# A change to a kernel

A Trainium2 kernel in Tile. Each change is traced through the code before it is run; then its result is given, and at the end why.

## The inputs

From the reference program:

~~~python
D_MODEL = 1024
BATCH = 1
SEQ = 256
DEPTH = 2
F32 = jnp.float32
GRID_W = 64
CTX_LEN = 256
EPS = 1e-6
LRU_WIDTH = D_MODEL // 2
LRU_BLOCKS = 8
LRU_BLOCK = LRU_WIDTH // LRU_BLOCKS
LRU_C = 8.0
CONV_W = 4
CONV_PAD = (2, 1)
GLA_HEADS = 4
GLA_DK = 64
GLA_DV = 128
GLA_KEY = GLA_HEADS * GLA_DK
GLA_VAL = GLA_HEADS * GLA_DV
GLA_RANK = 16
GLA_TAU = 16.0
GLA_CHUNK = 64
MIX_WIDTH = LRU_WIDTH + GLA_VAL
EVEN_SPLITS = (LRU_WIDTH, LRU_WIDTH, GLA_KEY, GLA_KEY, GLA_VAL, GLA_VAL, GLA_RANK, GLA_RANK)
EVEN_IN = sum(EVEN_SPLITS)
ATT_HEADS = 8
KV_HEADS = 2
Q_PER_KV = ATT_HEADS // KV_HEADS
HEAD_DIM = 128
ROPE_THETA = 10000.0
Q_BLOCK = 128
QKV_SPLITS = (ATT_HEADS * HEAD_DIM, KV_HEADS * HEAD_DIM, KV_HEADS * HEAD_DIM)
QKV_WIDTH = sum(QKV_SPLITS)
N_GROUPS = 4
EXPERTS_PER_GROUP = 4
N_EXPERTS = N_GROUPS * EXPERTS_PER_GROUP
EXPERT_HIDDEN = 512
TOP_K = 2
kernel_name = "hybrid_rglru_gla_gqa_hmoe_dit"
~~~

The reference program's inputs, by name, type and shape:

~~~text
x: float32 [1, 256, 1024]
c: float32 [1, 1024]
ctx: float32 [1, 256, 1024]
c_ctx: float32 [1024]
norm1: float32 [2, 1024]
norm2: float32 [2, 1024]
w_ada: float32 [2, 1024, 6144]
b_ada: float32 [2, 6144]
ev_w_in: float32 [1, 1024, 2592]
ev_conv_w: float32 [1, 4, 512]
ev_conv_b: float32 [1, 512]
ev_lru_wa: float32 [1, 2, 8, 64, 64]
ev_lru_ba: float32 [1, 2, 512]
ev_lru_wi: float32 [1, 2, 8, 64, 64]
ev_lru_bi: float32 [1, 2, 512]
ev_lru_lam: float32 [1, 2, 512]
ev_gla_wg: float32 [1, 2, 16, 256]
ev_gla_bg: float32 [1, 2, 256]
ev_gla_norm: float32 [1, 128]
ev_w_out: float32 [1, 1024, 1024]
od_w_qkv: float32 [1, 1024, 1536]
od_q_norm: float32 [1, 128]
od_k_norm: float32 [1, 128]
od_w_o: float32 [1, 1024, 1024]
moe_wg: float32 [2, 1024, 4]
moe_bg: float32 [2, 4]
moe_we: float32 [2, 1024, 16]
moe_be: float32 [2, 16]
moe_w1: float32 [2, 16, 1024, 512]
moe_w3: float32 [2, 16, 1024, 512]
moe_w2: float32 [2, 16, 512, 1024]
~~~

## The kernel

This version passes the check below. Parts that the changes do not touch are left out, as marked.

~~~python
from contextlib import ExitStack
import numpy as np
import concourse.bass as bass
import concourse.tile as tile
from concourse import mybir
from concourse._compat import with_exitstack
from concourse.masks import make_identity
F32 = mybir.dt.float32
F32R = mybir.dt.float32r
BF16 = mybir.dt.bfloat16
I32 = mybir.dt.int32
AF = mybir.ActivationFunctionType
ALU = mybir.AluOpType
AX = mybir.AxisListType
PSUM = bass.MemoryType.PSUM
DRAM = bass.MemoryType.DRAM
P = 128
D = 1024
KD = D // P
# ... lines 20 to 25 stand in the diff
GELU_C = 0.7978845608028654
ADA_IN = (0, 0, 3, 3, 3, 3, 2, 2, 2, 2)
ADA_OUT = (0, 0)
FIRST = 0
BEH = 3
FH = 1
ADA_GAP = 24 - sum(ADA_IN) - sum(ADA_OUT)
LATE_T = 3
RO_LAG = 5
KA = 1
KA0 = 1
XH_AT = 3
# ... lines 38 to 47 left out
PIN = dict(pair='p', px='g')
# ... lines 49 to 67 left out
KKM = 1
# ... lines 69 to 86 left out
AT = 3
LATE = 0
N1_ACT = ()
XN_ACT = ()
XN_POOL = ()
LO_POOL = ()
KV_POOL = 0
N_V = 2
ZY = 1
LATER = 0
CAP = 1
X_POOL = ()
F_ORDER = (2, 3, 0, 1)
P_DVE = (0,)
FIN_HIGH = 0
# ... lines 102 to 108 stand in the diff
N_D4 = 8
X4 = 1
YB = 2
B1_ = 1
ATT_LAG = 2
N_ACC = 4
N_RAW = 4
N_SPLIT = 4
class Pinned:
    def __init__(self, tc, engine):
        self.tc, self.engine, self.on = tc, engine, False
    def __getattr__(self, name):
# ... lines 121 to 128 left out
def backbone(ctx, tc, I, out):
    nc = tc.nc
    act, dve, pool, pe, sp = (Pinned(tc, e) for e in (nc.scalar, nc.vector, nc.gpsimd, nc.tensor, nc.sync))
    def pin(where):
        names = PIN.get(where, "")
        for e, nm in ((act, "a"), (dve, "d"), (pool, "g"), (pe, "p"), (sp, "s")):
            e.on = nm in names
    const = ctx.enter_context(tc.tile_pool(name="const", bufs=1))
    rt = ctx.enter_context(tc.tile_pool(name="rt", bufs=1))
    raw_p = ctx.enter_context(tc.tile_pool(name="raw", bufs=N_RAW))
    split_p = ctx.enter_context(tc.tile_pool(name="split", bufs=N_SPLIT))
    acc_p = ctx.enter_context(tc.tile_pool(name="acc", bufs=N_ACC, space=PSUM))
    aux_p = ctx.enter_context(tc.tile_pool(name="aux", bufs=3, space=PSUM))
    ada_p = ctx.enter_context(tc.tile_pool(name="ada", bufs=1, space=PSUM))
    dram = ctx.enter_context(tc.tile_pool(name="dram", bufs=1, space=DRAM))
    def acc():
        return acc_p.tile([P, 512], F32, tag="acc", name="acc")
    def aux():
        return aux_p.tile([P, 512], F32, tag="aux", name="aux")
    order, where = [], {}
    slots = [(split_p, ("hi", "lo"))] * N_ADA + [(raw_p, "raw")] * N_RAW
    def plan(key, src):
        where[key] = len(order)
        order.append((key, src))
    def plan_unit(name, w, b):
        for h in range(2):
            plan((name, b, h), w[b, :, h * 2048:(h + 1) * 2048])
    def ada_src(l, j, k):
        return I["w_ada"][l].rearrange("(p k) n -> p k n", k=KD)[:, k, j * 2048:(j + 1) * 2048]
    loaded = {}
    state = {"next": 0, "turn": 0, "high": True, "cap": 10 ** 6, "behind": None, "hold": None, "one": None}
    class Pair:
# ... lines 161 to 165 left out
    def load(r, src):
        if isinstance(src, list):
            for n, x in enumerate(src):
                sp.dma_start(r[:, n * 512:(n + 1) * 512].rearrange("p (s n) -> p s n", s=2), x)
            return
        n = 1024 if state["next"] >= len(order) - CUT else 2048
        for c in range(0, 2048, n):
            sp.dma_start(r[:, c:c + n], src[:, c:c + n])
    def pump(end):
        while state["next"] < min(len(order), end, state["cap"]):
            k, src = order[state["next"]]
            state["turn"] %= len(slots)
# ... lines 178 to 183 stand in the diff
            elif len(tag) == 2:
                r = Pair(*(pl.tile([P, 1024], F32R, tag=t, name="raw").bitcast(F32) for t in tag))
                for n in range(2):
                    if isinstance(src, list):
                        load(r.tiles[n], src[2 * n:2 * n + 2])
                    else:
                        w = 512 if state["next"] >= len(order) - CUT2 else 1024
                        for c in range(0, 1024, w):
                            sp.dma_start(r.tiles[n][:, c:c + w], src[:, n * 1024 + c:n * 1024 + c + w])
            else:
                r = pl.tile([P, 2048], F32, tag=tag, name="raw")
                if state["behind"] is not None:
                    pool.tensor_copy(r[:, 0:1], state["behind"])
                load(r, src)
# ... lines 198 to 200 left out
    def feed(key):
        state["fed"] = where[key]
        pump(state["fed"] + len(slots))
        return loaded.pop(key)
    def less_slots(pl):
        state["turn"] = sum(p is not pl for p, _ in slots[:state["turn"]])
        slots[:] = [x for x in slots if x[0] is not pl]
    def more_slots(pl, n, tag="raw"):
# ... lines 209 to 212 left out
    def plan_ad0(n):
        w = I["w_ada"][0].rearrange("(p k) n -> p k n", k=KD)
        for h in range(2):
            plan(("ad0", n, h), [w[:, k, 0:2048].rearrange("p (s q n) -> p s q n", s=2, q=4)[:, :, n, :]
                                 for k in range(4 * h, 4 * h + 4)])
    plan_ad0(0)
    for n, b in enumerate((0, 1, 2, 3, 4)):
        for h in range(2):
            plan(("w_in", b, h), I["w_in"][b, :, h * 2048:(h + 1) * 2048])
            if n == 0:
                plan_ad0(1 + 2 * h)
            if n + h == 0:
                plan_ad0(2)
            for _ in range(ADA_IN[2 * n + h]):
                plan(("ada", *ada_left[0]), ada_src(*ada_left.pop(0)))
    for b in range(2):
        for h in (1, 0):
            plan(("w_out", b, h), I["w_out"][b, :, h * 2048:(h + 1) * 2048])
            for _ in range(ADA_OUT[1 - h] if b == 0 else 0):
                plan(("ada", *ada_left[0]), ada_src(*ada_left.pop(0)))
    def plan_ada(n):
        for a in ada_left[:n]:
# ... lines 235 to 259 stand in the diff
    plan_ada(KA0)
    plan_unit("w_qkv", I["w_qkv"], 2)
    plan_ada(KA)
    for b in range(2):
        plan_unit("w_qkv", I["w_qkv"], b)
        plan_ada(KQ)
    plan_ada(16 - KA0 - KA - 2 * KQ)
    for b in range(2):
        plan_unit("w_o", I["w_o"], b)
    def plan_pair(p, n, h):
        for o in range(2):
            if n < 2:
                w13(n, 1, 2 * p + o, h)
            else:
                w2_(1, 2 * p + o, h)
# ... lines 275 to 285 left out
    sp.dma_start(cv, I["cvec"])
    n1c = const.tile([P, 2, KD], F32, name="n1c")
    sp.dma_start(n1c, I["n1c"])
    b1c = const.tile([P, 2, KD], F32, name="b1c")
    sp.dma_start(b1c, I["b1c"])
    mod = [const.tile([P, 512], F32, name=f"mod{l}") for l in range(2)]
    sp.dma_start(mod[0], I["bada"][0])
# ... lines 293 to 295 left out
    act.activation(ce, cv, AF.Exp, scale=-1.0)
# ... lines 297 to 302 left out
    dve.tensor_reduce(sel, ident.rearrange("p (g e) -> p e g", g=4)[:, 0:20, :], axis=AX.X, op=ALU.add)
    half_neg = const.tile([P, 16], F32, name="half_neg")
    pool.memset(half_neg, -0.5)
    def rsqrt(dst, ssum, n, scale):
        v = const.tile([P, n], F32, tag="rs_v", name="rs_v", bufs=3)
        dve.tensor_scalar(v, ssum, scale, EPS, op0=ALU.mult, op1=ALU.add)
# ... lines 309 to 318 left out
            ada_ps["ps"] = ada_p.tile([P, 512], F32, tag="ada", name="ada")
        ps, b = ada_ps["ps"], 3 * l + j
# ... lines 321 to 354 left out
        ps = aux()
# ... lines 356 to 365 left out
        ps = aux()
# ... lines 367 to 412 left out
    def split(src, on_act=True):
        hi = split_p.tile([P, 1024], F32R, tag="hi", name="whi")
        lo = split_p.tile([P, 1024], F32R, tag="lo", name="wlo")
        with ExitStack() as high:
            if state["high"]:
                high.enter_context(tc.high_priority())
            if on_act:
                if state["one"] is None:
                    act.activation(hi, src, AF.Copy)
                else:
                    act.activation(hi, src, AF.Copy, scale=state["one"])
            else:
                dve.tensor_copy(hi, src)
            e = state["lo"]
            if los:
                e = pool if los.pop(0) == "1" else dve
            e.tensor_tensor(lo, src, hi.bitcast(F32), op=ALU.subtract)
        return hi, lo
    def high_if(x):
        return tc.high_priority() if x else ExitStack()
    def mm3(ps, a, b, first, last):
        pe.matmul(ps, a[0], b[0], start=first, stop=False)
        pe.matmul(ps, a[0], b[1], start=False, stop=False)
        pe.matmul(ps, a[1], b[0], start=False, stop=last)
# ... lines 437 to 445 left out
    def unit_cols(name, b, hT, done, tokens_still, tiles=range(4), halves=(0, 1), after=None, on_act=True,
                  by_tile=False):
        hh, hl = hT
        pss = {m: acc() for m in tiles}
        if by_tile:
            parts = []
            for h in halves:
                raw = feed((name, b, h))
# ... lines 454 to 465 left out
        for n, h in enumerate(halves):
            raw = feed((name, b, h))
            for q in range(2):
                wh, wl = split(raw[:, q * 1024:(q + 1) * 1024], on_act)
                for m in tiles:
                    for kk in range(2):
                        k = 4 * h + 2 * q + kk
                        first, last = n + q + kk == 0, n + q + kk == 3
# ... lines 474 to 503 left out
        ps, rows = aux(), tmp("rows")
# ... lines 505 to 537 left out
    def first_unit(hT, finish, done):
        hh, hl = hT
        pss = [acc() for _ in range(4)]
        todo = [lambda n=n, f=f: f(n) for n in range(1, 4) for f in (lambda n: ad0(n, 0), lambda n: ad0(n, 1), finish)]
        at = list(AD0)
# ... lines 543 to 546 left out
        for n in range(4):
            if n % 2 == 0:
                raw = feed(("w_in", 0, n // 2))
            state["lo"] = pool if LO_U0[n] == "1" else dve
            wh, wl = split(raw[:, n % 2 * 1024:(n % 2 + 1) * 1024])
# ... lines 552 to 567 left out
    iota = rt.tile([P, P], F32, name="iota")
    tid = rt.tile([P, 4], F32, name="tid")
    def load_router():
# ... lines 571 to 576 left out
        pool.affine_select(tri[:, 0, :], tri[:, 0, :], pattern=[[1, P]], compare_op=ALU.is_gt, fill=0.0,
                           base=0, channel_multiplier=-1)
# ... lines 579 to 613 left out
        for nm, m, c, b in (("A2", n2, 0, 3 * l + 2), ("B2", mod[l], 2, 3 * l + 1)):
# ... lines 615 to 622 left out
        ps = aux()
# ... lines 624 to 627 left out
        ps = aux()
# ... lines 629 to 638 left out
    def route(l, NT, tmp, stream, h2_of, router):
        R = Route()
        t0 = 4 - NT
        rw, cb, R.c2 = router
        pl = ada_p.tile([P, 512], F32, tag="ada", name="pl") if l else acc()
        lg = R.lg = rt.tile([P, NT, 20], F32, tag="lg", name="lg")
        R.h2 = {}
        rss = {}
        xts = {}
        R.rk = rt.tile([P, NT, 5, 4], F32, tag="rk", name="rk")
        R.Mf = rt.tile([P, NT, 4, 4], F32, tag="Mf", name="Mf")
        R.Mb = rt.tile([P, NT, NE], BF16, tag="Mb", name="Mb")
# ... lines 651 to 673 left out
        def logits(t, hf, part=None):
# ... lines 675 to 709 left out
        def scale(t):
            rss[t] = rt.tile([P, 1], F32, tag=f"r2{t}", name="r2")
            rsqrt_of(rss[t], ssq[:, t0 + t, 1:2], 1)
        def tile_(t, on_pool=False):
# ... lines 714 to 731 left out
            for n in range(2):
                a = tmp("xa2")
                if on_pool:
                    act.activation(a, x[:, n * 512:(n + 1) * 512], AF.Copy, scale=rss[t])
# ... lines 736 to 741 left out
        R.tile, R.logits, R.scale, R.halves_0 = tile_, both, scale, halves_0
        R.finish = lambda early=None: route_end(R, l, NT, early)
        return R
    def route_end(R, l, NT, early=None):
        NTK, lg = NT * P, R.lg
        def st(name, *shape):
            return rt.tile([P, NT, *shape], F32, tag=name, name=name)
        def bc(a, n=4):
            return a.to_broadcast([P, NT, n])
        pp = aux()
        for t in range(NT):
            for t2 in range(t + 1):
                pe.matmul(pp[:, t * NE:(t + 1) * NE], tri[:, int(t2 < t), :], R.Mb[:, t2, :],
                          start=(t2 == 0), stop=(t2 == t))
        for t in range(NT):
            pe.matmul(pp[:, 64:64 + NE], tri[:, 1, :], R.Mb[:, t, :], start=(t == 0), stop=(t == NT - 1))
        def weights():
            M = [st(f"M{k}", 4, 4) for k in range(2)]
            ek, tm = (rt.tile([P, 80], F32, tag=n, name=n)[:, 0:NT * NE].rearrange("p (t e) -> p t e", t=NT)
                      for n in ("ge", "gt"))
            g0 = R.rk[:, :, 0, :].unsqueeze(3).to_broadcast([P, NT, 4, 4])
            mk = [st(f"m{k}", 1) for k in range(2)]
            for k in range(2):
                for t in range(NT):
                    e_ = ek[:, t].rearrange("p (g e) -> p g e", g=4)
                    dve.tensor_scalar(e_, R.rk[:, t, 1:5, :], float(k), None, op0=ALU.is_equal)
                    dve.scalar_tensor_tensor(M[k][:, t], g0[:, t], 0.0, e_, op0=ALU.is_equal, op1=ALU.mult)
            M = [m.rearrange("p t g e -> p t (g e)") for m in M]
            for k in range(2):
                dve.tensor_tensor(tm, M[k], lg[:, :, 4:20], op=ALU.mult)
                dve.tensor_reduce(mk[k], tm, axis=AX.X, op=ALU.add)
            gm, ex, gs = st("gm", 1), st("ex", 4), st("gs", 1)
            dve.tensor_reduce(gm, lg[:, :, 0:4], axis=AX.X, op=ALU.max)
            dve.tensor_tensor(ex, lg[:, :, 0:4], bc(gm), op=ALU.subtract)
            act.activation(ex, ex, AF.Exp)
            dve.tensor_reduce(gs, ex, axis=AX.X, op=ALU.add)
            wq = [st(f"wq{k}", 1) for k in range(2)]
            m1, m2 = mk
            dve.tensor_tensor(m2, m2, m1, op=ALU.subtract)
            act.activation(m2, m2, AF.Exp)
            dve.scalar_tensor_tensor(gs, m2, 1.0, gs, op0=ALU.add, op1=ALU.mult)
# ... lines 783 to 826 stand in the diff
    def gather(l, dst, idx):
        n = h2d[l].shape[0]
        pool.indirect_dma_start(out=dst, out_offset=None, in_=h2d[l],
                                in_offset=bass.IndirectOffsetOnAxis(ap=idx, axis=0),
                                bounds_check=n - 1, oob_is_err=False)
    def scatter(l, idx, src):
        n = yd[l].shape[0]
        pool.indirect_dma_start(out=yd[l], out_offset=bass.IndirectOffsetOnAxis(ap=idx, axis=0),
                                in_=src, in_offset=None, bounds_check=n - 1, oob_is_err=False)
    def spare(l, wk, d4, e, jx, jw, nb=2, c2=None):
        ci = wk.tile([P, 2], I32, tag="ci", name="ci")
        cw = wk.tile([P, 1], F32, tag="cw", name="cw")
        dve.tensor_copy(ci[:, 0:1], jx[:, bass.ds(e, 1)])
        dve.tensor_copy(ci[:, 1:2], jx[:, bass.ds(e + NE, 1)])
        dve.tensor_copy(cw, jw[:, bass.ds(e, 1)])
        xg = d4("xgv")
        pool.memset(xg, 0.0)
        gather(l, xg, ci[:, 0:1])
        xT = d4("xTv")
        for hf in range(2):
            ps = aux()
            for kk in range(4):
                k = 4 * hf + kk
                pe.transpose(ps[:, kk * P:(kk + 1) * P], xg[:, k * P:(k + 1) * P], ident)
            if c2 is None:
                act.activation(xT[:, hf * 512:(hf + 1) * 512], ps, AF.Copy)
                continue
            for kk in range(4):
                k = 4 * hf + kk
                dve.tensor_scalar(xT[:, k * P:(k + 1) * P], ps[:, kk * P:(kk + 1) * P], c2["A2"][:, k, :],
                                  c2["B2"][:, k, :], op0=ALU.mult, op1=ALU.add)
        he = wk.tile([P, 4, P], F32, tag="he", name="hev", bufs=nb)
        for m in range(4):
            ps = aux()
            for n, w in enumerate((I["w1"], I["w3"])):
                wt = d4("wv")
                wv, src = wt.rearrange("p (k n) -> p k n", k=KD), w[l, bass.ds(e, 1)]
                if l:
                    src = src.rearrange("o (h p k) n -> h (o p) k n", h=2, k=4)
                    for h in range(2):
                        sp.dma_start(wv[:, 4 * h:4 * h + 4, :], src[h, :, :, m * P:(m + 1) * P])
                else:
                    src = src.rearrange("o (p k) n -> (o p) k n", k=KD)
                    sp.dma_start(wv, src[:, :, m * P:(m + 1) * P])
# ... lines 871 to 873 left out
            sl = wk.tile([P, 512], F32, tag="sl", name="slv", bufs=nb)
            act.activation(sl[:, 0:P], ps[:, 0:P], AF.Silu)
            dve.tensor_tensor(he[:, m, :], sl[:, 0:P], ps[:, P:2 * P], op=ALU.mult)
        ps = aux()
        for k in range(4):
            pe.transpose(ps[:, k * P:(k + 1) * P], he[:, k, :], ident)
        hT = wk.tile([P, 512], F32, tag="sl", name="hTv", bufs=nb)
        act.activation(hT, ps, AF.Copy)
        y = d4("yv")
        for m in range(4):
            wt = d4("wv")
            src = I["w2"][l, bass.ds(e, 1)].rearrange("o (k p) n -> (o p) k n", p=P)
# ... lines 886 to 892 left out
    for t in range(4):
        src = I["ctx"] if t < 2 else I["x"]
        sp.dma_start(xres[:, t, :], src[(t % 2) * P:(t % 2 + 1) * P, :])
    pa = ExitStack()
    hp = pa.enter_context(tc.tile_pool(name="hp", bufs=1))
# ... lines 898 to 904 left out
            return raw2_p.tile([P, 2048], F32, tag="raw", name=name).rearrange("p (m n) -> p m n", m=4)
# ... lines 906 to 915 left out
    sp4, nsp4, e_, w_, w2s, s_ = (hp.tile([P, 4, 2], F32, name=f"lam{n}") for n in range(6))
    act.activation(e_, lam, AF.Abs)
    act.activation(e_, e_, AF.Exp, scale=-1.0)
    dve.tensor_scalar(w_, e_, 2.0, None, op0=ALU.add)
    dve.reciprocal(w_, w_)
    dve.tensor_tensor(w_, w_, e_, op=ALU.mult)
    dve.tensor_tensor(w2s, w_, w_, op=ALU.mult)
# ... lines 923 to 926 left out
    dve.tensor_tensor(s_, s_, w_, op=ALU.mult)
    dve.tensor_scalar(w_, lam, -1.0, 0.0, op0=ALU.mult, op1=ALU.max)
    dve.scalar_tensor_tensor(s_, s_, 2.0, w_, op0=ALU.mult, op1=ALU.add)
# ... lines 930 to 955 left out
        act.activation(q, q, AF.Sqrt, scale=0.25)
# ... lines 957 to 1002 left out
    for kk in range(2):
        for c in range(4):
            k = 2 * c + kk
            hf = tmp("hf")
# ... lines 1007 to 1018 left out
    act.activation(az, az, AF.Exp, scale=-1.0)
# ... lines 1020 to 1032 left out
    for d in range(2):
        dd = slice(2 * d, 2 * d + 2)
        g4 = g[:, dd, :].rearrange("p n (c i) -> p (n c) i", i=CH)
        last = g4[:, :, CH - 1:CH] if d == 0 else g4[:, :, 0:1]
# ... lines 1037 to 1055 left out
        ps = aux()
# ... lines 1057 to 1060 left out
    for d in range(2):
        seq = list(range(8)) if d == 0 else [3, 2, 1, 0, 7, 6, 5, 4]
        for ct in range(2):
            n4 = 2 * d + ct
            dsb = [aux(), aux()]
            for c in seq[:-1]:
                pr, t = c % 2, c // 2
                row = slice(pr * CH, (pr + 1) * CH)
# ... lines 1069 to 1073 left out
            st = xres[:, n4, :].rearrange("p (c e) -> p c e", c=8)
            for n, c in enumerate(seq[:-1]):
                nx = seq[n + 1]
                ds = dsb[c % 2][:, (c // 2) * P:(c // 2 + 1) * P]
# ... lines 1078 to 1088 left out
        act.activation(th, ps, AF.Tanh, scale=0.5)
        dve.scalar_tensor_tensor(th, th, 1.0, ps, op0=ALU.add, op1=ALU.mult)
# ... lines 1091 to 1099 left out
    half = [slice(pr * CH, (pr + 1) * CH) for pr in range(2)]
    for tpr in range(2):
        at = {}
# ... lines 1103 to 1129 left out
        ps = [aux(), aux()]
# ... lines 1131 to 1175 left out
        dve.tensor_tensor(x3, x2, ps, op=ALU.mult)
        act.activation(x3, x3, AF.Tanh, scale=GELU_C)
        dve.scalar_tensor_tensor(x3, x3, 1.0, ps, op0=ALU.add, op1=ALU.mult)
# ... lines 1179 to 1181 left out
        ps = aux()
# ... lines 1183 to 1191 left out
    for t in range(4):
        src = I["ctx"] if t < 2 else I["x"]
        pool.dma_start(xres[:, t, :], src[(t % 2) * P:(t % 2 + 1) * P, :])
# ... lines 1195 to 1206 left out
    R = route(0, 4, tmp, lambda t: int(t < 2), h2_of, router)
    R.AB = AB
    for n in range(2):
        def add_res(t, ps, n=n):
            y = tmp("y")
            sl = slice(n * 512, (n + 1) * 512)
# ... lines 1213 to 1215 left out
            if n == 1:
                R.scale(t)
# ... lines 1218 to 1224 left out
        unit_cols("w_out", n, (mhi, mlo), add_res, True, halves=(1, 0), by_tile=(n == 1),
# ... lines 1226 to 1229 left out
        more_slots(split_p, N_SP0, ("hi", "lo"))
        less_slots(split_p)
    flush()
    for t in range(LATE_T, 4):
        R.tile(t, True)
    R.finish()
    pa.close()
    pm = ExitStack()
    xh_p = ctx.enter_context(tc.tile_pool(name="xh", bufs=2, reuse_waits="tile"))
    parts_p = pm.enter_context(tc.tile_pool(name="parts", bufs=N_PARTS, reuse_waits="tile"))
    wk = pm.enter_context(tc.tile_pool(name="wk", bufs=1, reuse_waits="tile"))
# ... lines 1241 to 1248 stand in the diff
    def rowt(name):
# ... lines 1250 to 1301 stand in the diff
            fetch_x(e)
    xgs0 = xgs[0]
    prep_x(0)
    prep_x(1)
    state["behind"] = (wgt[:, 0:1], xgs0[:, 0:1], xs[0][0][:, 0, 0:1].bitcast(F32), ident[:, 0:1])[BEH]
    more_slots(raw2_p, N_RAW2 - R_ST - R_YB)
    more_slots(parts_p, N_PARTS)
# ... lines 1309 to 1316 stand in the diff
    pin("m0")
    if LO0:
        state["lo"] = pool
    hidden(0, 0, 0)
    state["behind"] = None
    if LO0 < 2:
        state["lo"] = dve
    parts = {}
# ... lines 1325 to 1331 stand in the diff
                    pt = parts_p.tile([P, 2048], F32, tag="raw", name="pt")
                    parts[t] = fetch_moe(0, {"ya": pt[:, 0:D], "yb": pt[:, D:2 * D]}.get, t, 4)
                else:
                    parts[t] = fetch_moe(0, d4, t, 4)
    def add_parts():
        for t in F_ORDER:
            ya, yb = parts[t]
# ... lines 1339 to 1345 stand in the diff
        state["lo"] = dve
        state["high"] = True
        sl = wk.tile([P, 512], F32, tag="sl", name="sl")
        act.activation(sl, hs[e, 0], AF.Silu)
        hidden(e, 1, 0)
        get_parts(0, e)
        hidden(e, 1, 1)
        he = wk.tile([P, 4, P], F32, tag="he", name="he")
        with high_if(HE):
            dve.tensor_tensor(he.rearrange("q k p -> q p k"), sl.rearrange("q (p k) -> q p k", k=4),
                              hs[e, 1].rearrange("q (p k) -> q p k", k=4), op=ALU.mult)
# ... lines 1357 to 1417 stand in the diff
            (pool if (t, n) in X_POOL else dve).tensor_tensor(xres[:, t, sl], xres[:, t, sl], y, op=ALU.add)
            square(t, n, wk.tile([P, 512], F32, tag=("sl", "he")[n], name="jk"))
    A1, B1 = A1B1
    hs1 = [{}, {}]
    def norm1(s, tiles, xn_of, v_of):
        xn = {}
        for t in tiles:
            rs = rt.tile([P, 1], F32, tag=f"r1{t}", name="r1")
            rsqrt_of(rs, ssq[:, t, 1:2], 1)
            xn[t] = xn_of(t)
            if s in XN_ACT:
                act.activation(xn[t], xres[:, t, :], AF.Copy, scale=rs)
# ... lines 1430 to 1433 left out
        for k2 in range(0, KD, 2):
            ps = aux()
            for k in (k2, k2 + 1):
                for n, t in enumerate(tiles):
                    c = 256 * (k - k2) + n * P
                    pe.transpose(ps[:, c:c + P], xn[t][:, k * P:(k + 1) * P], ident)
            for k in (k2, k2 + 1):
                v = v_of()
                if s in N1_ACT:
                    act.activation(v, ps[:, 256 * (k - k2):256 * (k - k2) + 256], AF.Identity,
                                   scale=A1[:, k, s:s + 1], bias=B1[:, k, s:s + 1])
# ... lines 1445 to 1447 left out
                for n, t in enumerate(tiles):
                    hi, lo = (x[t][:, k, :] for x in hs1)
                    act.activation(hi, v[:, n * P:(n + 1) * P], AF.Copy)
                    (pool if (s, k % 2) in LO_POOL else dve).tensor_tensor(
                        lo, v[:, n * P:(n + 1) * P], hi.bitcast(F32), op=ALU.subtract)
# ... lines 1453 to 1459 left out
    if GATE:
        state["one"] = wk.tile([P, 512], F32, tag=("sl", "he")[GATE - 1], name="one")[:, 0:1]
        act.activation(state["one"], ones, AF.Copy)
    for t in range(2):
        for n in range(2):
            hs1[n][t] = xh_p.tile([P, KD, P], F32R, tag=("xh", "xl")[n], name="h1")
    norm1(1, (0, 1), lambda t: parts[t][0], lambda: wk.tile([P, 256], F32, tag="v", name="v", bufs=N_V))
# ... lines 1467 to 1483 left out
        h = raw3_p.tile([P, KD, 256], F32R, tag="raw", name="h1")
# ... lines 1485 to 1504 left out
        hs_ = hp1.tile([P, n], F32, tag="hs", name="hs", bufs=4)
# ... lines 1506 to 1532 left out
        return [pl.tile(shape, F32R, name=name + x) for x in "hl"]
    def put(dst, src, at=lambda x: x):
# ... lines 1535 to 1538 left out
    def mm(ps, a, b, first=True, last=True):
# ... lines 1540 to 1593 left out
    ohi = raw3_p.tile([P, KD, 256], F32R, tag="raw", name="ohi")
    olo = raw3_p.tile([P, KD, 256], F32R, tag="raw", name="olo")
# ... lines 1596 to 1598 left out
        ps = acc()
# ... lines 1600 to 1602 left out
        dve.tensor_reduce(mx, ps, axis=AX.X, op=ALU.max)
        dve.tensor_scalar(mx, mx, -SC, None, op0=ALU.mult)
        p = prob[h, t] = tmp1("p")
        act.activation(p, ps, AF.Exp, scale=SC, bias=mx, accum_out=sm)
# ... lines 1607 to 1648 left out
    h2_p = ctx.enter_context(tc.tile_pool(name="h2", bufs=1, side="right", reuse_waits="tile"))
# ... lines 1650 to 1660 left out
        def add_res1(t, ps, n=n):
# ... lines 1662 to 1679 left out
    HC, OH = P // 2, {}
    def one_hots(q):
        oh, es = h2_p.tile([P, 2, 4, HC], F32R, tag="oh", name="oh", bufs=1), slice(4 * q, 4 * q + 4)
# ... lines 1683 to 1696 left out
    def rowt1(name, left=[mod[0]]):
        return left.pop() if left else wk.tile([P, 512], F32, tag="g2", name=name)
# ... lines 1699 to 1702 left out
        dve.tensor_tensor(dst, R.M[k], R.wq[k].to_broadcast([P, 2, NE]), op=ALU.mult)
# ... lines 1704 to 1709 left out
    def gather_quad(q, k2, bank):
# ... lines 1711 to 1715 left out
        oh, ps = OH[q], bank()
# ... lines 1717 to 1727 left out
        ps, es = ada_p.tile([P, 512], F32, tag="ada", name="cT"), slice(2 * p, 2 * p + 2)
# ... lines 1729 to 1743 left out
    rv = nc.values_load(R.cnt[0:1, 0:1], min_val=0, max_val=2 * P)
    with tc.If(rv > HC):
        ws = ExitStack()
        wk = ws.enter_context(tc.tile_pool(name="wks", bufs=1, reuse_waits="tile"))
        wvs = [x4[0][1].rearrange("p k n -> p (k n)"), None]
        def d4b(name):
# ... lines 1750 to 1753 left out
            return wk.tile([P, D], F32, tag="d4", name=name, bufs=N_D4B)
# ... lines 1755 to 1763 left out
        for base in range(HC, 2 * P, P):
# ... lines 1765 to 1775 left out
    wk = pm.enter_context(tc.tile_pool(name="wk1", bufs=1, reuse_waits="tile"))
# ... lines 1777 to 1780 left out
    def half_of(p, n, h, between=None):
        if h == 0:
            hs2[p, n] = aux()
        raws = [feed((n, 1, 2 * p + o, h)) for o in range(2)]
        for kk in range(4):
# ... lines 1786 to 1793 left out
    for p in range(NE // 2):
# ... lines 1795 to 1802 left out
        sl, he = (wk.tile([P, 512], F32, tag="y", name=nm, bufs=4) for nm in ("sl", "he"))
# ... lines 1804 to 1822 left out
        py = [aux(), aux()]
        for h in range(2):
            raws = [feed((2, 1, 2 * p + o, h)) for o in range(2)]
            for i in range(4):
                n, kk = (i % 2, i // 2) if p >= NE // 2 - KKM else (i // 2, i % 2)
# ... lines 1828 to 1832 left out
        for n in range(2):
            yh, yl = (wk.tile([P, 512], F32R, tag="y", name=nm, bufs=4) for nm in ("yh", "yl"))
# ... lines 1835 to 1855 left out
def _layout(i):
# ... lines 1857 to 1874 left out
    def units(w, cols):
        w = w.reshape(KD, P, -1).transpose(1, 0, 2)
        return np.stack([w[:, :, c:c + 512].reshape(P, KD * 512) for c in cols])
# ... lines 1878 to 1902 left out
    for g, nm in enumerate(("ev_lru_wa", "ev_lru_wi")):
# ... lines 1904 to 1908 left out
    same = j // CH == q // CH
    f["gmask"] = np.stack([same & (j <= q), same & (j >= q)], axis=1).astype(np.int32)
    rw = np.zeros((2, P, KD, 20), np.float32)
    for nm, cs in (("moe_wg", slice(0, 4)), ("moe_we", slice(4, 20))):
# ... lines 1913 to 1936 left out
~~~

## The check

Each version is built for the chip and then run in the instruction-level simulator with its race detector on. The run must end, and the outputs must be finite and agree with the reference within bounds. A version can fail by a data race, a semaphore race, a deadlock, NaN or inf, wrong values, a read of memory that it has not written, or a refusal by the build. The simulator fills memory that was never written with NaN and refuses most reads of bytes that still belong to an earlier tile. Tile gives a tile its slot at its first write; tiles of one tag take their slots in the order in which the code first writes them, while other ready work may be reordered; a deadlock over slots is found when the kernel is built. The race detector takes semaphore waits and drains, with what follows from them, as order. Queue order serves between TensorE's matmuls and transposes, except in the row-tile case below; on another engine it does not order a compute instruction's write after an earlier compute instruction's read, whatever the distance. It also counts as data races, when nothing orders them, two engines on one PSUM bank and 32-partition quadrant, reads included; two matmuls from different row tiles of one tiling mode into one bank and quadrant; and two Pool instructions in which different Q7 cores both read or both write the same 16 partitions, the cores being counted from each operand's start partition. A wait on an engine's compute instruction covers its earlier compute instructions. Most reads of SBUF or PSUM bytes last written under another tensor's name are refused, padding included.

## Change 1, to the kernel above

~~~diff
--- before.py
+++ after.py
@@ -20,6 +20,9 @@
 NTOK = 512
 EPS = 1e-6
 NE = 16
+NU = 12
+BIG = 8
+SEQ = (0, 1, 8, 2, 3, 9, 4, 5, 10, 6, 7, 11)
 FAR = 16384.0
 HEADS = 4
 CH = 64
@@ -102,7 +105,7 @@
 GATE = 2
 ROWS_AT = 0
 AHEAD = 4
-LESS = 5
+LESS = 4
 HE = 1
 YH = 1
 N_LAST = 2
@@ -178,6 +181,8 @@
             pl, tag = slots[state["turn"]]
             if not tag and state["next"] - len(slots) >= state["fed"] - 1:
                 break
+            if callable(src):
+                src = src()
             if not tag:
                 r = pl
                 load(r, src)
@@ -235,25 +240,40 @@
             plan(("ada", *a), ada_src(*a))
         del ada_left[:n]
     plan_ada(ADA_GAP)
-    def w13(n, l, e, h):
+    def w13_src(n, l, e, h):
         w = I[("w1", "w3")[n]][l, e]
         if l:
-            plan((n, l, e, h), w.rearrange("(h p k) n -> h p (k n)", h=2, k=4)[h])
-            return
-        w = w.rearrange("(p k) n -> p (k n)", k=KD)
-        plan((n, l, e, h), w[:, h * 2048:(h + 1) * 2048])
+            return w.rearrange("(h p k) n -> h p (k n)", h=2, k=4)[h]
+        w = w.rearrange("(p k) n -> p (k n)" if isinstance(e, int) else "o (p k) n -> (o p) (k n)", k=KD)
+        return w[:, h * 2048:(h + 1) * 2048]
+    def w2_src(l, e, h):
+        w = I["w2"][l, e].rearrange("(p k) n -> p (k n)" if isinstance(e, int) else "o (p k) n -> (o p) (k n)", k=4)
+        return w[:, h * 2048:(h + 1) * 2048]
+    def w13(n, l, e, h):
+        plan((n, l, e, h), w13_src(n, l, e, h))
     def w2_(l, e, h):
-        w = I["w2"][l, e].rearrange("(p k) n -> p (k n)", k=4)
-        plan((2, l, e, h), w[:, h * 2048:(h + 1) * 2048])
+        plan((2, l, e, h), w2_src(l, e, h))
+    expert_at = {0: 0}
+    def ranks(u):
+        return (u,) if u < BIG else (u, u + 4)
+    def plan_unit0(i, n, h):
+        for o, r in enumerate(ranks(SEQ[i])):
+            if n < 2:
+                plan((n, 0, i, o, h), lambda r=r: w13_src(n, 0, expert_at[r], h))
+            else:
+                plan((2, 0, i, o, h), lambda r=r: w2_src(0, expert_at[r], h))
     mark = len(order)
-    w13(0, 0, 0, 0)
-    for e in range(NE):
+    state["cap"] = mark + 6
+    plan_unit0(0, 0, 0)
+    for i in range(NU):
         for n, h in ((0, 1), (1, 0), (1, 1)):
-            w13(n, 0, e, h)
-        if e + 1 < NE:
-            w13(0, 0, e + 1, 0)
+            plan_unit0(i, n, h)
+        if 0 < i < NU - 1:
+            plan_unit0(i + 1, 0, 0)
         for h in range(2):
-            w2_(0, e, h)
+            plan_unit0(i, 2, h)
+        if i == 0:
+            plan_unit0(1, 0, 0)
     if N_SP0:
         order[mark:mark + N_SP0 + 4 - FIRST] = order[mark + N_SP0:mark + N_SP0 + 4 - FIRST] + order[mark:mark + N_SP0]
         where.update((key, n) for n, (key, _) in enumerate(order))
@@ -783,44 +803,91 @@
             dve.reciprocal(wq[0], gs)
             dve.tensor_tensor(wq[1], m2, wq[0], op=ALU.mult)
             return M, wq
+        def units(counts):
+            cf, rank, cap = (rt.tile([P, NE], F32, tag=nm, name=nm) for nm in ("cf", "rank", "cap"))
+            R.unit, R.half = (rt.tile([P, NE], F32, name=nm) for nm in ("unit", "half"))
+            big = aux()[:, 0:NE * NE].rearrange("p (i j) -> p i j", i=NE)
+            dve.tensor_scalar(cf, iota[:, 0:NE], -1.0 / NE, None, op0=ALU.mult)
+            dve.memset(cf[:, 0:1], float(2 * NTOK))
+            dve.tensor_tensor(cf, counts, cf, op=ALU.add)
+            ci, cj = (cf.unsqueeze(d).to_broadcast([P, NE, NE]) for d in (2, 1))
+            dve.tensor_tensor(big, cj, ci, op=ALU.is_gt)
+            dve.tensor_reduce(rank, big, axis=AX.X, op=ALU.add)
+            dve.tensor_tensor(big, rank.unsqueeze(1).to_broadcast([P, NE, NE]),
+                              iota[:, 0:NE].unsqueeze(2).to_broadcast([P, NE, NE]), op=ALU.is_equal)
+            dve.tensor_tensor(big, big, iota[:, 0:NE].unsqueeze(1).to_broadcast([P, NE, NE]), op=ALU.mult)
+            dve.tensor_reduce(cf, big, axis=AX.X, op=ALU.add)
+            R.order = rt.tile([P, NE], I32, name="order")
+            dve.tensor_copy(R.order, cf)
+            dve.tensor_scalar(R.half, rank, float(BIG + 4), None, op0=ALU.is_ge)
+            dve.scalar_tensor_tensor(R.unit, R.half, -4.0, rank, op0=ALU.mult, op1=ALU.add)
+            dve.tensor_scalar(cap, rank, float(BIG), None, op0=ALU.is_ge)
+            dve.tensor_scalar(cap, cap, -float(P // 2), float(P), op0=ALU.mult, op1=ALU.add)
+            return cap
         R.pp = pp[:, 0:NT * NE].rearrange("p (t e) -> p t e", t=NT)
         if l:
             early(R)
+        cap = units(pp[:, 64:64 + NE]) if l == 0 else None
         M, wq = weights()
         pos = st("pos", NE)
         dve.tensor_copy(pos, pp[:, 0:NT * NE].rearrange("p (t e) -> p t e", t=NT))
         cnt = rt.tile([P, 1], F32, tag="cnt", name="cnt")
         R.cnt = rt.tile([P, 1], I32, tag="cnti", name="cnti")
-        dve.tensor_reduce(cnt, pp[:, 64:64 + NE], axis=AX.X, op=ALU.max)
+        if l:
+            dve.tensor_reduce(cnt, pp[:, 64:64 + NE], axis=AX.X, op=ALU.max)
+        else:
+            over = rt.tile([P, NE], F32, tag="cf", name="over")
+            dve.tensor_tensor(over, pp[:, 64:64 + NE], cap, op=ALU.subtract)
+            dve.tensor_reduce(cnt, over, axis=AX.X, op=ALU.max)
+            dve.tensor_scalar(cnt, cnt, 0.0, None, op0=ALU.max)
         dve.tensor_copy(R.cnt, cnt)
-        def prepare():
+        def prepare(to_units=False, room=None):
             tp_ = st("tp_", NE)
-            R.pk = [st(f"pk{k}", 1) for k in range(2)]
+            R.pk = [st(f"pk{k}" if room is None else f"pks{k}", 1) for k in range(2)]
             R.vals = []
+            at = pos
+            if l == 0:
+                at = R.Mf.rearrange("p t g e -> p t (g e)")
+                capb = cap.unsqueeze(1).to_broadcast([P, NT, NE])
+                if to_units:
+                    halfb = R.half.unsqueeze(1).to_broadcast([P, NT, NE])
+                    dve.tensor_tensor(at, pos, capb, op=ALU.is_ge)
+                    dve.scalar_tensor_tensor(at, at, FAR, pos, op0=ALU.mult, op1=ALU.add)
+                    dve.scalar_tensor_tensor(at, halfb, float(P // 2), at, op0=ALU.mult, op1=ALU.add)
+                else:
+                    dve.tensor_tensor(at, pos, capb, op=ALU.subtract)
+            n_ = NU if to_units else NE
             for k in range(2):
-                dve.tensor_tensor(tp_, M[k], pos, op=ALU.mult)
+                dve.tensor_tensor(tp_, M[k], at, op=ALU.mult)
                 dve.tensor_reduce(R.pk[k], tp_, axis=AX.X, op=ALU.add)
-                v = rt.tile([P, NT, 3, NE], F32, tag=f"vals{k}", name=f"vals{k}")
+                v = (room or (lambda n: rt.tile([P, NT, 3, n_], F32, tag=n, name=n)))(f"vals{k}")
                 row = rt.tile([P, NT], F32, tag=f"dst{k}", name=f"dst{k}")
                 dve.tensor_scalar(row, tid[:, 0:NT], float(k * NTK), None, op0=ALU.add)
-                for n, s in enumerate((tid[:, 0:NT], row, wq[k].rearrange("p t o -> p (t o)"))):
-                    dve.tensor_tensor(v[:, :, n, :], M[k], s.unsqueeze(2).to_broadcast([P, NT, NE]), op=ALU.mult)
+                m, w_ = M[k], (row, wq[k].rearrange("p t o -> p (t o)"), tid[:, 0:NT])
+                if to_units:
+                    m, uk = v[:, :, 0, :], st("uk", 1)
+                    dve.tensor_tensor(tp_, M[k], R.unit.unsqueeze(1).to_broadcast([P, NT, NE]), op=ALU.mult)
+                    dve.tensor_reduce(uk, tp_, axis=AX.X, op=ALU.add)
+                    dve.tensor_tensor(m, iota[:, 0:NU].unsqueeze(1).to_broadcast([P, NT, NU]),
+                                      uk.to_broadcast([P, NT, NU]), op=ALU.is_equal)
+                for n, x in zip((1, 2, 0), w_):
+                    dve.tensor_tensor(v[:, :, n, :], m, x.unsqueeze(2).to_broadcast([P, NT, n_]), op=ALU.mult)
                 R.vals.append(v)
         def tables(base, nm):
-            ps = aux()
+            ps, ne = aux(), R.vals[0].shape[3]
             for n in range(2 * NT):
                 t, k = n // 2, n % 2
                 oh = rt.tile([P, P], F32, tag="oh", name="oh", bufs=N_OH)
                 dve.tensor_scalar(oh, iota, float(base), R.pk[k][:, t, :], op0=ALU.add, op1=ALU.is_equal)
-                pe.matmul(ps[:, 0:48], oh, R.vals[k][:, t].rearrange("p a e -> p (a e)"),
+                pe.matmul(ps[:, 0:3 * ne], oh, R.vals[k][:, t].rearrange("p a e -> p (a e)"),
                           start=(n == 0), stop=(n == 2 * NT - 1))
-            w = rt.tile([P, NE], F32, tag=nm + "w", name=nm + "w")
-            ix = rt.tile([P, 2 * NE], I32, tag=nm + "i", name=nm + "i")
-            far = rt.tile([P, 2 * NE], F32, tag=nm + "f", name=nm + "f")
-            dve.tensor_scalar(far, ps[:, 0:32], 0.0, FAR, op0=ALU.is_equal, op1=ALU.mult)
-            dve.scalar_tensor_tensor(far, ps[:, 0:32], -1.0, far, op0=ALU.add, op1=ALU.add)
+            w = rt.tile([P, ne], F32, tag=nm + "w", name=nm + "w")
+            ix = rt.tile([P, 2 * ne], I32, tag=nm + "i", name=nm + "i")
+            far = rt.tile([P, 2 * ne], F32, tag=nm + "f", name=nm + "f")
+            dve.tensor_scalar(far, ps[:, 0:2 * ne], 0.0, FAR, op0=ALU.is_equal, op1=ALU.mult)
+            dve.scalar_tensor_tensor(far, ps[:, 0:2 * ne], -1.0, far, op0=ALU.add, op1=ALU.add)
             dve.tensor_copy(ix, far)
-            dve.tensor_copy(w, ps[:, 32:48])
+            dve.tensor_copy(w, ps[:, 2 * ne:3 * ne])
             return ix, w
         R.M, R.pos, R.wq, R.prepare, R.tables = M, pos, wq, prepare, tables
         return R
@@ -1241,8 +1308,17 @@
     def d4(name):
         return wk.tile([P, D], F32, tag="d4", name=name, bufs=N_D4)
     pin("tb")
-    R.prepare()
+    R.prepare(True)
+    slot_of = R.pk, R.vals
     ix, wgt = R.tables(0, "t0")
+    class Lazy(dict):
+        def __missing__(self, r):
+            v = nc.values_load(R.order[0:1, r:r + 1], engines=(mybir.EngineType.SP,), min_val=0, max_val=NE - 1,
+                               skip_runtime_bounds_check_because="a place among the experts")
+            self[r] = bass.ds(v, 1)
+            return self[r]
+    expert_at = Lazy(expert_at)
+    state["cap"] = 10 ** 6
     for f in state["hold"]:
         f()
     state["hold"] = None
@@ -1250,52 +1326,65 @@
         return wk.tile([P, 512], F32, tag="g2", name=name, bufs=4)
     xs, hs = {}, {}
     xgs = {}
-    def fetch_x(e):
-        if e < NE:
-            xg = xgs[e] = d4("xg")
-            if e < N_D4 - 2:
+    def fetch_x(i):
+        if i < NU:
+            xg = xgs[i] = d4("xg")
+            if i < N_D4 - 2:
                 pool.memset(xg, 0.0)
-            gather(0, xg, ix[:, e:e + 1])
-    def prep_x(e):
-        xg = xgs.pop(e)
-        xh = xh_p.tile([P, KD, P], F32R, tag="xh", name="xh")
-        xl = xh_p.tile([P, KD, P], F32R, tag="xl", name="xl")
+            gather(0, xg, ix[:, SEQ[i]:SEQ[i] + 1])
+    def prep_x(i):
+        xg = xgs.pop(i)
+        two = SEQ[i] >= BIG
+        xh = xh_p.tile([P, KD, P], F32 if two else F32R, tag="xh", name="xf" if two else "xh")
+        xl = None if two else xh_p.tile([P, KD, P], F32R, tag="xl", name="xl")
         for hf in range(2):
             ps = aux()
             for kk in range(4):
                 k = 4 * hf + kk
                 pe.transpose(ps[:, kk * P:(kk + 1) * P], xg[:, k * P:(k + 1) * P], ident)
-            a, b = (x[:, 4 * hf:4 * hf + 4, :].rearrange("p k n -> p (k n)") for x in (xh, xl))
+            a = xh[:, 4 * hf:4 * hf + 4, :].rearrange("p k n -> p (k n)")
             act.activation(a, ps, AF.Copy)
-            dve.tensor_tensor(b, ps, a.bitcast(F32), op=ALU.subtract)
-        xs[e] = xh, xl
-    def hidden(e, n, h):
+            if not two:
+                b = xl[:, 4 * hf:4 * hf + 4, :].rearrange("p k n -> p (k n)")
+                dve.tensor_tensor(b, ps, a.bitcast(F32), op=ALU.subtract)
+        xs[i] = xh, xl
+    def halves(ps, lhsT, raws, sl, first, last):
+        for o in range(2):
+            c = slice(o * (P // 2), (o + 1) * (P // 2))
+            pe.matmul(ps[c, :], lhsT[:, c], raws[o][:, sl], start=first, stop=last)
+    def hidden(i, n, h):
         if h == 0:
-            hs[e, n] = acc()
-        raw = feed((n, 0, e, h))
-        xh, xl = xs[e]
+            hs[i, n] = acc()
+        xh, xl = xs[i]
+        raws = [feed((n, 0, i, o, h)) for o in range(len(ranks(SEQ[i])))]
+        if len(raws) == 2:
+            for kk in range(4):
+                k = 4 * h + kk
+                halves(hs[i, n], xh[:, k, :], raws, slice(kk * 512, (kk + 1) * 512), k == 0, k == KD - 1)
+            return
         for q in range(2):
-            wh, wl = split(raw[:, q * 1024:(q + 1) * 1024])
+            wh, wl = split(raws[0][:, q * 1024:(q + 1) * 1024])
             for kk in range(2):
                 k = 4 * h + 2 * q + kk
-                mm3(hs[e, n], (xh[:, k, :], xl[:, k, :]), [x[:, kk * 512:(kk + 1) * 512] for x in (wh, wl)],
+                mm3(hs[i, n], (xh[:, k, :], xl[:, k, :]), [x[:, kk * 512:(kk + 1) * 512] for x in (wh, wl)],
                     k == 0, k == KD - 1)
     state["high"] = False
     back = [wk.tile([P, 512], F32R, name=f"back{n}") for n in range(N_LAST)]
     last_y = {}
-    def last_tokens(e):
-        v = [rt.tile([P, 4, 1], F32, tag=f"lt{n}", name="lt") for n in range(2)]
-        le = slice(e, e + 1)
-        m0, m1 = (m[:, :, le] for m in R.M)
-        dve.tensor_tensor(v[0], m0, m1, op=ALU.add)
-        dve.scalar_tensor_tensor(v[1], R.pos[:, :, le], 1.0, v[0], op0=ALU.add, op1=ALU.mult)
-        dve.tensor_scalar(v[1], v[1], -1.0, None, op0=ALU.add)
+    def last_tokens(i):
+        u = slice(SEQ[i], SEQ[i] + 1)
+        v = [rt.tile([P, 4, 1], F32, tag=f"lt{k}", name="lt") for k in range(2)]
+        for k in range(2):
+            dve.tensor_scalar(v[k], slot_of[0][k], 1.0, None, op0=ALU.add)
+            dve.scalar_tensor_tensor(v[k], slot_of[1][k][:, :, 0, u], 0.0, v[k], op0=ALU.is_gt, op1=ALU.mult)
+            dve.tensor_scalar(v[k], v[k], -1.0, None, op0=ALU.add)
         ps = aux()
         for t in range(4):
             ow = rt.tile([P, P], F32, tag="oh", name="ow", bufs=N_OH)
-            dve.tensor_scalar(ow, iota, v[1][:, t, :], None, op0=ALU.is_equal)
+            dve.tensor_scalar(ow, iota, v[0][:, t, :], None, op0=ALU.is_equal)
+            dve.scalar_tensor_tensor(ow, iota, v[1][:, t, :], ow, op0=ALU.is_equal, op1=ALU.add)
             pe.transpose(ps[:, t * P:(t + 1) * P], ow, ident)
-        act.activation(back[e - NE], ps, AF.Copy)
+        act.activation(back[i - NU], ps, AF.Copy)
     pin("px")
     for e in range(2):
         with high_if(FH):
@@ -1309,8 +1398,10 @@
     if BH < 1:
         state["behind"] = None
     rv = nc.values_load(R.cnt[0:1, 0:1], min_val=0, max_val=NTOK)
-    with tc.If(rv > P):
-        for base in range(P, NTOK, P):
+    with tc.If(rv > 0):
+        vals = d4("vals").rearrange("p (k n) -> p k n", k=2)[:, :, 0:12 * NE]
+        R.prepare(room=lambda n: vals[:, int(n[-1]), :].rearrange("p (t a e) -> p t a e", t=4, a=3))
+        for base in range(0, NTOK - P // 2, P):
             jx, jw = R.tables(base, "tv")
             with tc.For_i(0, NE, 1) as e:
                 spare(0, wk, d4, e, jx, jw, 1)
@@ -1325,7 +1416,7 @@
     if CAP:
         state["cap"] = where["w_qkv", 2, 0] + CAP - 1 - KA0
     def get_parts(at, e):
-        if at == AT and e == NE - N_LAST + LATER:
+        if at == AT and e == NU - N_LAST + LATER:
             state["cap"] = len(order)
             for t in F_ORDER:
                 if t < N_PARTS:
@@ -1339,7 +1430,8 @@
             (dve if t in P_DVE else pool).tensor_tensor(ya, ya, yb, op=ALU.add)
     for e in range(2, AHEAD):
         fetch_x(e)
-    for e in range(NE):
+    for e in range(NU):
+        two = SEQ[e] >= BIG
         if AHEAD > 2:
             fetch_x(e + AHEAD)
         hidden(e, 0, 1)
@@ -1357,61 +1449,72 @@
         ps = aux()
         for k in range(4):
             pe.transpose(ps[:, k * P:(k + 1) * P], he[:, k, :], ident)
-        hh = wk.tile([P, 512], F32R, tag="hh", name="hh")
-        hl = wk.tile([P, 512], F32R, tag="hl", name="hl")
+        hh = wk.tile([P, 512], F32 if two else F32R, tag="hh", name="hf" if two else "hh")
+        if not two:
+            hl = wk.tile([P, 512], F32R, tag="hl", name="hl")
         with high_if(HE):
             act.activation(hh, ps, AF.Copy)
-            dve.tensor_tensor(hl, ps, hh.bitcast(F32), op=ALU.subtract)
+            if not two:
+                dve.tensor_tensor(hl, ps, hh.bitcast(F32), op=ALU.subtract)
         get_parts(1, e)
-        if e + 1 < NE:
+        if 0 < e < NU - 1:
             hidden(e + 1, 0, 0)
         get_parts(2, e)
         py = [acc(), acc()]
         for h in range(2):
-            raw = feed((2, 0, e, h))
+            raws = [feed((2, 0, e, o, h)) for o in range(1 + two)]
+            if two:
+                for n in range(2):
+                    for kk in range(2):
+                        k = 2 * h + kk
+                        halves(py[n], hh[:, k * P:(k + 1) * P], raws,
+                               slice(kk * D + n * 512, kk * D + (n + 1) * 512), k == 0, k == 3)
+                continue
             for q in range(2):
-                wh, wl = split(raw[:, q * 1024:(q + 1) * 1024])
+                wh, wl = split(raws[0][:, q * 1024:(q + 1) * 1024])
                 k = 2 * h + q
                 ks = slice(k * P, (k + 1) * P)
                 for n in range(2):
                     ws = slice(n * 512, (n + 1) * 512)
                     mm3(py[n], (hh[:, ks], hl[:, ks]), (wh[:, ws], wl[:, ws]), k == 0, k == 3)
+        if e == 0:
+            hidden(1, 0, 0)
         get_parts(3, e)
-        if e + 2 < NE:
+        if e + 2 < NU:
             if AHEAD == 2:
                 fetch_x(e + 2)
             prep_x(e + 2)
-        if e == NE - LESS:
+        if e == NU - LESS:
             less_slots(parts_p)
         if e == 2:
             A1B1 = ada_cols(1)
             for n in range(N_LAST):
-                last_tokens(NE - 1 - n)
+                last_tokens(NU - 1 - n)
         if e == 4:
             g2 = [rows_pe(rowt, i, 2, mod[0], 2) for i in range(2)]
-        if e >= NE - N_LAST:
+        if e >= NU - N_LAST:
             yh, yl = last_y[e] = [wk.tile([P, D], F32R, tag="d4", name="yl", bufs=N_D4) for _ in range(2)]
             for n in range(2):
                 sl = slice(n * 512, (n + 1) * 512)
-                act.activation(yh[:, sl], py[n], AF.Copy, scale=wgt[:, e:e + 1])
-                dve.scalar_tensor_tensor(yl[:, sl], py[n], wgt[:, e:e + 1], yh[:, sl].bitcast(F32),
+                act.activation(yh[:, sl], py[n], AF.Copy, scale=wgt[:, SEQ[e]:SEQ[e] + 1])
+                dve.scalar_tensor_tensor(yl[:, sl], py[n], wgt[:, SEQ[e]:SEQ[e] + 1], yh[:, sl].bitcast(F32),
                                          op0=ALU.mult, op1=ALU.subtract)
-            if e == NE - 1 - (not LATE) * (N_LAST - 1):
+            if e == NU - 1 - (not LATE) * (N_LAST - 1):
                 get_parts(4, e)
                 add_parts()
         else:
             y = d4("y")
             for n in range(2):
-                act.activation(y[:, n * 512:(n + 1) * 512], py[n], AF.Copy, scale=wgt[:, e:e + 1])
-            scatter(0, ix[:, NE + e:NE + e + 1], y)
+                act.activation(y[:, n * 512:(n + 1) * 512], py[n], AF.Copy, scale=wgt[:, SEQ[e]:SEQ[e] + 1])
+            scatter(0, ix[:, NU + SEQ[e]:NU + SEQ[e] + 1], y)
     def finish_moe(t):
         for n in range(2):
             sl = slice(n * 512, (n + 1) * 512)
             ps = (acc, aux)[n]()
-            for e in range(NE - N_LAST, NE):
+            for e in range(NU - N_LAST, NU):
                 for k in range(2):
-                    pe.matmul(ps, back[e - NE][:, t * P:(t + 1) * P], last_y[e][k][:, sl],
-                              start=(e + k == NE - N_LAST), stop=(e + k == NE))
+                    pe.matmul(ps, back[e - NU][:, t * P:(t + 1) * P], last_y[e][k][:, sl],
+                              start=(e + k == NU - N_LAST), stop=(e + k == NU))
             y = parts[t][0][:, sl]
             dve.tensor_tensor(y, ps, y, op=ALU.add)
             dve.tensor_tensor(y, y, g2[int(t < 2)][n], op=ALU.mult)
~~~

### Trace

1. The diff, hunk by hunk.
- Constants: `NU = 12`, `BIG = 8`, `SEQ`; `LESS` 5 to 4.
- `pump`: a callable `src` is resolved at load time.
- Plan: layer-0 keys become `(n, 0, i, o, h)`, two loads per paired unit, source via `expert_at`; `cap = mark + 6`.
- `route_end`: new `units` (tags `cf`, `rank`, `cap`; `unit`, `half`, `order`; one `aux` tile `big`); `cnt` from `over`; `prepare` writes `at` into `R.Mf`; value columns reordered; `tables` sized by `ne`.
- After `pin("tb")`: `slot_of`, `Lazy` with `values_load` on SP.
- `fetch_x`, `prep_x`, `halves`, `hidden`, `last_tokens`: `ix[:, SEQ[i]]`, fp32 tiles under tags `xh`, `hh`, matmuls into `ps[0:64]` and `ps[64:128]`.
- The `If`: `rv > 0`, `prepare(room=...)` in a `d4` tile.
- Main loop and `finish_moe`: `NU` for `NE`.

2. `units`, PSUM operands. `big` is 256 fp32 columns of one `aux` bank. `tensor_tensor(big, cj, ci)` has two SBUF inputs; `tensor_tensor(big, big, iota...)` and `tensor_tensor(cf, counts, cf)` have one PSUM input each. The Trainium skill, PSUM — Partial Sum Buffer, says a VectorE instruction may take at most one tensor input from PSUM and must write 4-byte elements there; both hold, every write being fp32. `pp` and `big` take two of the three `aux` slots, and every reader of `big` stands inside `units`, so it is released before `tables`.

3. Ranking by hand. `cf` column j is `counts[j] - j/16`; column 0 is `counts[0] + 1024`. `pp[:, 64:80]` is `tri[:, 1, :]` against `R.Mb`, the same totals on each partition if that mask is all ones; its fill lines are left out. Counts are integers and `j/16 < 1`, so no ties. `ci` = `cf.unsqueeze(2)` is `cf[i]`, `cj` is `cf[j]`; `big[i, j] = cf[j] > cf[i]`, the sum over j is the descending rank, expert 0 gets rank 0, matching `expert_at = {0: 0}`. Then `big[i, j] = (rank[j] == i) * j`, so `order[i]` is the expert of rank i. This takes `iota[:, j] = j`; `tables` uses `iota + base` as slot number, and the fill is left out.

4. Units and capacity. Rank 5: half 0, unit 5, cap 128. Rank 8: half 0, unit 8, cap 64. Rank 12: half 1, unit 8, cap 64. Rank 15: unit 11. `ranks(8) = (8, 12)`, so `o = 0` is the weight for slots 0..63 and `o = 1` for 64..127, as `halves` slices `c`.

5. Is tag `cf` a slot cycle? `over` takes tag `cf` (bufs 1); the last reader of `cf` is `tensor_copy(R.order, cf)`, earlier on VectorE and dependent on nothing later. `cap` has its own tag and lives into the `If`.

6. `at` in `R.Mf`: shape `[P, 4, 4, 4]` viewed `[P, 4, 16]`, same tile, written before read in `prepare`. `at = (pos >= cap) * FAR + pos + 64 * half`. An overflow token gets 16384 or more and matches no `iota`. Other readers of `R.Mf` are in lines left out.

7. Column order. The old code put `tid, row, wq` in columns 0, 1, 2. The new `zip((1, 2, 0), (row, wq, tid))` gives the same layout, and writes column 0 last, which matters because `m` is `v[:, :, 0, :]`. With `ne = 12`: `ix[:, 0:12]` gather, `ix[:, 12:24]` scatter, `ps[:, 24:36]` weights. `scatter` uses `NU + SEQ[e]`, at most 12 + 7 = 19 for e = 0..9. `tid` starts at 1, as the `-1.0` in `far` implies, so `is_gt 0.0` in `last_tokens` marks membership.

8. Plan against `feed`. Plan for i = 0: (0,0,0), (0,0,1), (0,1,0), (0,1,1), w2 h0, w2 h1, then unit 1. Code for e = 0: `hidden(0,0,0)`, `(0,0,1)`, `(0,1,0)`, `(0,1,1)`, two w2 feeds, then `if e == 0: hidden(1, 0, 0)`. For e = 1..10 `hidden(e+1,0,0)` precedes w2 in both; e = 11 has none in either. The six entries below `mark + 6` all use rank 0, so nothing resolved before `Lazy` asks for a missing key; the lambdas read `expert_at` through the closure, which sees the rebinding. The value of `N_SP0` and parts of phase A are left out.

9. Slots for paired loads. Two `feed` calls precede any matmul. The second pumps to `w + 1 + len(slots)`, exclusive, so entry `w + len(slots)` is traced before the readers of entry w. With Tile's own slot rings that load waits on SP for the release; matmuls need only w and w+1, both queued earlier, so no cycle. For fixed buffers (`not tag`) the break `next - len(slots) >= fed - 1` fires: `w >= (w + 1) - 1`. The buffer of w is not overwritten early.

10. `halves` and PSUM. Outputs start at partitions 0 and 64, M = 64, K = 128, N = 512: column tiles, not row tiles. The same PSUM page says `first_mm` clears a bank only on the quadrants written and groups in different quadrants are independent; `o = 0` writes quadrants 0, 1 and `o = 1` quadrants 2, 3, each with its own `start` at k = 0. All 128 partitions of `hs` and `py` are written before Silu or the copy reads. Both operands are fp32: `xh`/`hh` are F32 for paired units, and `raw` tiles are F32. A `Pair` slot sliced at `kk * 512` or `kk * D + n * 512` stays inside one 1024 half; its class body is left out. For w2, `k = 2h + kk`, column `kk * D + n * 512`, equals the old `q * 1024 + ws`.

11. Tags `xh`, `xl` (bufs 2). SEQ gives paired units at i = 2, 5, 8, 11. `prep_x(e + 2)` comes after all readers of `xs[e]`; `xl` is simply allocated less often. `acc`: e = 0 holds two `hs`, two `py`; `hs[1,0]` takes the slot freed by the Silu, already past.

12. Last units, i = 10 (unit 7) and i = 11 (unit 11). `back[i - NU]` is index -2, -1 with `N_LAST = 2`. Both k terms are summed; a token whose two experts are ranks 11 and 15 has distinct slots. An overflow token has `pk >= FAR`, no match. `slot_of` keeps `pk0`, `vals0`; the `If` uses `pks` tags and `room`, so they survive. `stop` at `e + k == 12` is e = 11, k = 1.

13. The `If`. `vals[:, k, 0:192]` is 4 × 3 × 16, all written before `tables`. `pos - cap` negative matches nothing; bases 0..384 cover the overflow, which is at most 512 − 64 = 448. Inside, `R.vals[0].shape[3]` is 16, so `jx[:, e + NE]` in `spare` is in range. `vals` holds one of eight `d4` slots beside `xgs[0]`, `xgs[1]` and the loop's tiles; the release across `For_i` is the builder's and is not shown. `yd` clearing is left out. Space: a few hundred bytes in `rt`, with `vals` tags shrinking from 768 to 576 bytes.

14. Weighing. No printed line yields a certain fault. The open points are builder behaviour: the SP-only dynamic source and the `d4` tile in the `If`. The riskiest new access is the pair of accumulation groups in one bank in `halves`; `c = slice(o * (P // 2), (o + 1) * (P // 2))` puts them in separate quadrants. The forecast is a pass.

Verdict before the run: it passes the check (chance of passing: 66 in 100).

### Result

The version deadlocked.

~~~text
DeadlockException: Deadlock detected!
Tile oh_2896 (needed by I-2897, InstTensorScalarPtr from kernel.py::126) is waiting for a slot of tag 'oh' (without tag= or offset=, a tile's tag is its name) of pool 'rt' (bufs=2); all of that tag's slots are held by oh_2890, oh_2893.
Tile xgv_2731 (needed by I-2714, BassTileLoopBlock from kernel.py::1406) is waiting for a slot of tag 'd4' of pool 'wk' (bufs=8); only 1 of that tag's slots is held (by vals_2663), but this control-flow block can't start until as many are free as its body uses.
If the tiles on a line above must be live at the same time, raise bufs= for their tag or give some of them another tag.
  line 2036, in kernel: with tile.TileContext(nc) as tc:
~~~

## Trying a fix

The second line of the message gives the fault: xgv_2731 cannot get tag d4, bufs 8, because the loop block needs as many free slots as its body uses, and vals_2663 holds one. The printed body of spare writes xgv, xTv, eight wv for w1 and w3, yv and four wv for w2: fifteen tiles, so it needs all eight slots. The changed line `vals = d4("vals")` holds its slot over every For_i, since the tables of the next base reads R.vals. The oh line of the message likely follows: those one-hots belong to a tables call behind the stopped loop. Step 13 left this release open. The values need 384 columns in a tag the body does not use. A g2 tile has 512, and its four slots are next wanted at e == 4.

~~~diff
--- before.py
+++ after.py
@@ -1400,5 +1400,5 @@
     rv = nc.values_load(R.cnt[0:1, 0:1], min_val=0, max_val=NTOK)
     with tc.If(rv > 0):
-        vals = d4("vals").rearrange("p (k n) -> p k n", k=2)[:, :, 0:12 * NE]
+        vals = rowt("vals").rearrange("p (k n) -> p k n", k=2)[:, :, 0:12 * NE]
         R.prepare(room=lambda n: vals[:, int(n[-1]), :].rearrange("p (t a e) -> p t a e", t=4, a=3))
         for base in range(0, NTOK - P // 2, P):
~~~

With vals in g2, no printed tile outside the loop keeps a d4 slot, so each For_i can claim all eight, and the next tables can still read its values. The halves of a g2 tile are 256 columns, enough for 192 each. The tag already has four slots, so no space is added, and vals is released before g2 is filled at e == 4. The main risk is a second fault that the deadlock hid, such as the dynamic SP loads or the numbers. Chance of passing: 62 in 100.

The patched version passed the check.

The run confirms the cure: the pass shows that the `d4` slot of `vals` was the obstacle; the patched version was not run on a chip. It keeps the whole change and adds no storage. The `g2` tile of `e == 4` that takes the slot of `vals` must now follow the reads of `vals`, but in the code it stands behind the `If` anyway. The try's "over every For_i" is false: the last reader is the `tables` of base 384, ahead of that base's `For_i`, so `vals` spans three of the four loops. That the overflow branch ran is not shown.

## Why change 1 failed

The deciding rule comes from the message: a control-flow block starts only when as many slots of a tag are free as its body uses. Seven free slots were refused, though the body would recycle them. In the earlier passing kernel the value tiles lived in `rt` under `vals0` and `vals1`, so nothing live across a `For_i` sat in the tag that `spare` cycles through.

On a chip. The build stops while the instructions are being ordered, so no program exists and nothing reaches a chip.

The trace in hindsight. Step 13 reached the place and left it open: "`vals` holds one of eight `d4` slots beside `xgs[0]`, `xgs[1]` and the loop's tiles; the release across `For_i` is the builder's and is not shown." The lifetime was printed in `tables`, and the `d4` calls in `spare` were never counted. The step never asked whether the slots left over were enough for the loop, and step 14 forecast a pass with the point unresolved. Step 14 also called the matmuls of `halves` the riskiest new access, but the patched version keeps them unchanged and passes. The exact entry rule appears only in the message.

`xgs[0]` and `xgs[1]` were not held: `prep_x(0)` and `prep_x(1)` consume them before the `If`, and the message names only `vals_2663`.

Step 7 miscounts: the largest `SEQ[e]` for e = 0..9 is 10, so the column is 12 + 10 = 22, not 19, still below 24.

To carry over. When tiles written before a `For_i` are still to be read after it ends and its body does not use them, count the slots of their tag that they hold and add the slots that the loop body uses, which is all `bufs` of them when the body writes that many tiles or more. If the sum exceeds `bufs`, release the outside tiles before the loop starts, give them another tag, or raise `bufs` until both fit.
